# A change to a kernel

A Trainium2 kernel in Tile. Each change is traced through the code before it is run; then its result is given, and at the end why.

## The inputs

From the reference program:

~~~python
D_MODEL = 2048
BATCH = 1
SEQ = 256
DEPTH = 1
NSA_HEADS = 8
NSA_KV_GROUPS = 2
NSA_HEAD_DIM = 128
CMP_LEN = 32
CMP_STRIDE = 16
SLC_BLOCK = 64
SLC_TOPK = 8
WINDOW = 512
WIN_QBLOCK = 128
SLC_QBLOCK = 64
SSD_INNER = D_MODEL
SSD_HEAD_DIM = 64
SSD_HEADS = SSD_INNER // SSD_HEAD_DIM
SSD_GROUPS = 4
SSD_STATE = 128
SSD_CONV = 4
SSD_CHUNK = 128
RET_HEADS = 4
RET_QK_DIM = 128
RET_V_DIM = 256
RET_CHUNK = 128
D_FF = -(-8 * D_MODEL // (3 * 256)) * 256
NSA_Q = NSA_HEADS * NSA_HEAD_DIM
NSA_KV = NSA_KV_GROUPS * NSA_HEAD_DIM
SSD_BC = SSD_GROUPS * SSD_STATE
SSD_CONV_DIM = SSD_INNER + 2 * SSD_BC
RET_QK = RET_HEADS * RET_QK_DIM
RET_V = RET_HEADS * RET_V_DIM
IN_SPLITS = (NSA_Q, 6 * NSA_KV, 3 * NSA_HEADS, SSD_INNER, SSD_CONV_DIM, SSD_HEADS, 2 * RET_QK, RET_V, RET_V, 3 * D_MODEL)
D_IN = sum(IN_SPLITS)
NEG_INF = -1e30
FORCE_SCORE = 1e9
EPS = 1e-6
kernel_name = 'hybrid_nsa_ssd_retention_block'
_first_inputs = setup_inputs
_narrow_inputs = setup_inputs
~~~

The reference program's inputs, by name, type and shape:

~~~text
x: float32 [1, 256, 2048]
norm_mix: float32 [1, 2048]
w_in: float32 [1, 2048, 16952]
cmp_k_pe: float32 [1, 32, 128]
cmp_k_w1: float32 [1, 4096, 128]
cmp_k_w2: float32 [1, 128, 128]
cmp_v_pe: float32 [1, 32, 128]
cmp_v_w1: float32 [1, 4096, 128]
cmp_v_w2: float32 [1, 128, 128]
conv_w: float32 [1, 4, 3072]
conv_b: float32 [1, 3072]
dt_bias: float32 [1, 32]
a_log: float32 [1, 32]
d_skip: float32 [1, 32]
ssd_norm: float32 [1, 2048]
ret_norm: float32 [1, 4, 256]
p_nsa: float32 [1, 1024, 2048]
p_ssd: float32 [1, 2048, 2048]
p_ret: float32 [1, 1024, 2048]
w_out: float32 [1, 2048, 2048]
norm_ffn: float32 [1, 2048]
w_gate: float32 [1, 2048, 5632]
w_up: float32 [1, 2048, 5632]
w_down: float32 [1, 5632, 2048]
norm_final: float32 [2048]
~~~

## The kernel

This version passes the check below. Parts that the changes do not touch are left out, as marked.

~~~python
import math
from collections import deque
from contextlib import ExitStack
import numpy as np
import concourse.bass as bass
import concourse.tile as tile
from concourse import mybir
F32 = mybir.dt.float32
F32R = mybir.dt.float32r
AF = mybir.ActivationFunctionType
OP = mybir.AluOpType
AX = mybir.AxisListType
PSUM = bass.MemoryType.PSUM
DRAM = bass.MemoryType.DRAM
P = 128
D = 2048
S = 256
NT = 2
KD = D // P
D_FF = 5632
KF = D_FF // P
EPS = 1e-6
NEG = -1e32
O_Q, O_KV, O_Z, O_X, O_B, O_C = 0, 1024, 2584, 4632, 6680, 7192
O_RQ, O_RV, O_RG, O_MG = 7736, 8760, 9784, 10808
NSA_SLOPES = [2.0 ** -(i + 1) for i in range(8)]
NCMP = 15
NC2 = 32
CMP_LEN, CMP_STRIDE = 32, 16
def _constants():
# ... lines 31 to 38 left out
    diff = (i[:, None] - i[None, :]).astype(np.float64)
# ... lines 40 to 57 left out
    for names in ([n for n in parts if n not in late + nsa], late, nsa):
        o = 0
        for n in names:
            off[n] = (o, o + parts[n].shape[1])
            o += parts[n].shape[1]
        packed.append(np.ascontiguousarray(np.concatenate([parts[n] for n in names], axis=1)))
    return (*packed, off)
_CST, _CSTR, _CSTN, _COFF = _constants()
_POFF = {}
def _params(i):
    def cols(a, n):
        return np.asarray(a).reshape(n, P).T
    parts = {
        "nmix": cols(i["norm_mix"], 16),
# ... lines 72 to 77 left out
        "vpe": np.asarray(i["cmp_v_pe"])[0].T,
        "dtb": np.broadcast_to(np.asarray(i["dt_bias"]), (P, 32)),
        "alog": np.broadcast_to(np.asarray(i["a_log"]), (P, 32)),
        "dskip": np.broadcast_to(np.asarray(i["d_skip"]), (P, 32)),
    }
    o = 0
    for n, a in parts.items():
        _POFF[n] = (o, o + a.shape[1])
        o += a.shape[1]
    return np.ascontiguousarray(np.concatenate(list(parts.values()), axis=1))
def _build(tc, a):
    nc = tc.nc
    ctx = ExitStack()
    w_in = a["w_in"]
    def pool(name, bufs=1, side=None, space=None, waits="tile"):
        kw = {}
        if space is not None:
            kw["space"] = space
        if side is not None:
            kw["side"] = side
        if space is not DRAM:
            kw["reuse_waits"] = waits
        es = ExitStack()
        p = es.enter_context(tc.tile_pool(name=name, bufs=bufs, **kw))
        return p, es
    cp, _c = pool("const", side="right")
    ctx.enter_context(_c)
    rawp, _c = pool("raw", 4, side="right")
    ctx.enter_context(_c)
    hlp, _c = pool("hl", 4)
    ctx.enter_context(_c)
    ap_, _c = pool("acts")
    ctx.enter_context(_c)
    mp, _c = pool("main", 4, space=PSUM)
    ctx.enter_context(_c)
    xp, _c = pool("aux", 4, space=PSUM)
    ctx.enter_context(_c)
    dp, _c = pool("bounce", 1, space=DRAM)
    ctx.enter_context(_c)
    def act(out, in_, func, **kw):
        nc.scalar.activation(out, in_, func, **kw)
    V = nc.vector
    def aux(name="ax"):
        return xp.tile([P, 512], F32, tag="ax", name=name)
    cst = cp.tile([P, _CST.shape[1]], F32, name="cst")
    prm = cp.tile([P, a["prm"].shape[1]], F32, name="prm")
    with tc.high_priority(offset=100000):
        nc.scalar.dma_start(prm, a["prm"])
    def C(n, of=None):
        lo, hi = _COFF[n]
        return (cst if of is None else of)[:, lo:hi]
    def R(n):
        lo, hi = _POFF[n]
        return prm[:, lo:hi]
    ident = C("ident")
    tri = C("tri")
    mhalf = cp.tile([P, 8], F32, name="mhalf")
    nc.gpsimd.memset(mhalf, -0.5)
    hconv = cp.tile([P, 120], F32, name="hconv")
    def transpose(out, in_):
        n = in_.shape[0]
        nc.tensor.transpose(out, in_, ident[:n, :n])
    def rsqrt(out, in_, scale, eps):
        n = out.shape[1]
        nc.gpsimd.tensor_scalar(out, in_, scale, eps, OP.mult, OP.add)
        nc.gpsimd.tensor_tensor(out, out, mhalf[:, :n], OP.pow)
    urgent, steady, slow = deque(), deque(), deque()
    def pump():
        for q in (urgent, steady, slow):
            if q:
                try:
                    next(q[0])
                except StopIteration:
                    q.popleft()
                return
    def drain(*queues):
        for q in queues:
            while q:
                for _ in q.popleft():
                    pass
    def pause(n):
        for _ in range(n):
            yield
    def stream(xh, xl, K, w, c0, n, evac, tail=0, before=None, fine=False):
        ps = [mp.tile([P, 512], F32, tag="mp", name=f"mp{t}") for t in range(NT)]
        cnt = 0
        held = []
        for kq in range(0, K, 2):
            if before is not None:
                before(kq)
            parts = lambda kq: [slice(0, 1), slice(1, 2)] if fine and kq == 0 else [slice(0, 2)]
            raw = rawp.tile([P, 2, 512], F32, tag="raw", name="raw")
            src = w[kq * P:(kq + 2) * P, c0:c0 + n].rearrange("(k p) c -> p k c", p=P)
            wh = hlp.tile([P, 2, 512], F32R, tag="wh", name="wh")
            wl = hlp.tile([P, 2, 512], F32R, tag="wl", name="wl")
            with tc.high_priority(offset=3000):
                for ks in parts(kq):
                    nc.sync.dma_start(raw[:, ks, :n], src[:, ks, :])
                    act(wh[:, ks, :n], raw[:, ks, :n], AF.Copy)
                    V.tensor_tensor(wl[:, ks, :n], raw[:, ks, :n], wh[:, ks, :n], OP.subtract)
            if kq == K - 4:
                drain(urgent)
            held += [(kq + kk, kk, t, wh, wl) for kk in range(2) for t in range(NT)]
            if kq >= K - 2 * tail and kq < K - 2:
                continue
            if tail and kq == K - 2:
                held.sort(key=lambda e: (e[2], e[0]))
            for k, kk, t, h, l in held:
                ts = slice(t * P, (t + 1) * P)
                o = ps[t][:, :n]
                for i, (xx, ww) in enumerate(((xh, h), (xh, l), (xl, h))):
                    mm = nc.tensor.matmul(o, xx[:, k, ts], ww[:, kk, :n], start=(k == 0 and i == 0),
                                          stop=(k == K - 1 and i == 2))
                    if tail and k >= K - 2 * tail:
                        tc.keep_in_program_order(mm)
                    cnt += 1
                    if cnt % 3 == 0:
                        pump()
                if tail and k == K - 1 and t < NT - 1:
                    evac(t, ps[t][:, :n])
            held = []
        drain(urgent, steady)
        for t in range(NT - 1 if tail else 0, NT):
            evac(t, ps[t][:, :n])
    def to_features(src, c0, scale, s0, dh, dl, k0):
        for b in range(0, 4, 2):
            ps = aux("tf")
            for bb in range(2):
                for t in range(NT):
                    transpose(ps[:, bb * S + t * P: bb * S + (t + 1) * P],
                              src[:, t, c0 + (b + bb) * P: c0 + (b + bb + 1) * P])
                    yield
            for bb in range(2):
                k = k0 + b + bb
                pv = ps[:, bb * S:(bb + 1) * S]
                sv = scale[:, s0 + b + bb: s0 + b + bb + 1]
                act(dh[:, k, :], pv, AF.Copy, scale=sv)
                V.scalar_tensor_tensor(dl[:, k, :], pv, sv, dh[:, k, :], OP.mult, OP.subtract)
    def exchange(pl, src, queue, tag="tq", bufs=1):
        tq = pl.tile([P, 4, 8, 32], F32, tag=tag, name="tq", bufs=bufs)
        st = pl.tile([P, 4, 8, 32], F32, tag="xs", name="st_x", bufs=1)
        for t in range(NT):
            V.transpose(tq.rearrange("p b (f t) q -> p t f b q", t=NT)[:, t], src[:, t, :].rearrange("p (f b q) -> p f b q", f=4, b=4))
        for x in range(4):
            for b in range(4):
                queue.dma_start(st[32 * b:32 * b + 32, x], tq[32 * x:32 * x + 32, b])
        return st
    def quarters(d, k, n):
        return d[:, k:k + n, :].rearrange("p f (t a q) -> p a (f t) q", t=NT, a=4)
    def task_exchange(pl, src, dh, dl, k0, scale=None, gap=24, **kw):
        st = exchange(pl, src, nc.gpsimd, **kw)
        yield from pause(gap)
        oh, ol = quarters(dh, k0, 4), quarters(dl, k0, 4)
        if scale is not None:
            for f in range(4):
                v = st.rearrange("p a (f t) q -> p f a (t q)", f=4)[:, f]
                V.tensor_scalar(v, v, scale[:, f:f + 1], None, OP.mult)
        act(oh, st, AF.Copy)
        V.tensor_tensor(ol, st, oh, OP.subtract)
    uh = ap_.tile([P, KD, S], F32R, tag="ah", name="uh")
    ul = ap_.tile([P, KD, S], F32R, tag="al", name="ul")
    xt_pool, xt_es = pool("xt", side="right")
    xT = xt_pool.tile([P, KD, S], F32, name="xT")
    xsq = xt_pool.tile([P, 2, S], F32, name="xsq")
    xTr = a["xT"].rearrange("(k p) t -> p k t", p=P)
    ones = cp.tile([P, 1], F32, name="ones")
    nc.gpsimd.memset(ones, 1.0)
    idle = xt_pool.tile([P, 384], F32, name="idle")
    V.memset(idle, 0.0)
    warm = cp.tile([P, 1], F32, name="warm")
    def load_x(k, queue):
        queue.dma_start(xT[:, k, :], xTr[:, k, :])
    def use_x(k):
        sv = R("nmix")[:, k:k + 1]
        act(uh[:, k, :], xT[:, k, :], AF.Copy, scale=sv)
        V.scalar_tensor_tensor(ul[:, k, :], xT[:, k, :], sv, uh[:, k, :], OP.mult, OP.subtract)
    def square_x(k):
        if k < 2:
            act(xsq[:, k, :], xT[:, k, :], AF.Square)
        else:
            act(xT[:, k, :], xT[:, k, :], AF.Square)
            V.tensor_tensor(xsq[:, k % 2, :], xsq[:, k % 2, :], xT[:, k, :], OP.add)
    rstd = cp.tile([P, 2], F32, name="rstd")
    hrstd = cp.tile([P, 2], F32, name="hrstd")
    def row_norm(ps):
        for t in range(NT):
            for i in range(2):
                nc.tensor.matmul(ps[:, t:t + 1], xsq[:, i, t * P:(t + 1) * P], ones, start=(i == 0), stop=(i == 1))
        ssq = cp.tile([P, 2], F32, name="ssq")
        V.tensor_copy(ssq, ps[:, 0:2])
        rsqrt(rstd, ssq, 1.0 / D, EPS)
        V.tensor_scalar(hrstd, rstd, 0.5, None, OP.mult)
        V.tensor_scalar(hconv[:, 0:96], R("convw"), 0.5, None, OP.mult)
        V.tensor_scalar(hconv[:, 96:120], R("convb"), 0.5, None, OP.mult)
    def proj(c0, n, evac, **kw):
        stream(uh, ul, KD, w_in, c0, n, evac, **kw)
    nyp, ny_es = pool("nsay")
    cbst = [nyp.tile([P, CMP_LEN // 2, P], F32R, tag=f"yn{i}", name=f"cbst{i}") for i in range(2)]
    bp, b_es = pool("bigT")
    ysh = bp.tile([P, KD, S], F32R, tag="bh", name="ysh")
    ysl = bp.tile([P, KD, S], F32R, tag="bl", name="ysl")
    np1, np1_es = pool("nsa1")
    def evac_to(get, scale=None):
        box = []
        def f(t, ps):
            if not box:
                box.append(get())
            n = ps.shape[1]
            act(box[0][:, t, :n], ps, AF.Copy, scale=(rstd if scale is None else scale)[:, t:t + 1])
        f.box = box
        return f
    def conv_pair(src, c0, ch, dst):
        ps = aux("cv")
        for b in range(2):
            for t in range(NT):
                transpose(ps[:, b * S + t * P: b * S + (t + 1) * P],
                          src[:, t, c0 + b * P: c0 + (b + 1) * P])
                yield
        for b in range(2):
            c = ch + b
            pv = ps[:, b * S:(b + 1) * S]
            d = dst[:, b, :]
            act(d, pv, AF.Identity, scale=hconv[:, 72 + c:73 + c], bias=hconv[:, 96 + c:97 + c])
            for j in range(1, 4):
                wj = hconv[:, (3 - j) * 24 + c:(3 - j) * 24 + c + 1]
                V.scalar_tensor_tensor(d[:, j:], pv[:, :S - j], wj, d[:, j:], OP.mult, OP.add)
        th = sp_.tile([P, 2, S], F32, tag="th", name="th", bufs=2)
        act(th, dst, AF.Tanh)
        V.scalar_tensor_tensor(dst, th, 1.0, dst, OP.add, OP.mult)
    HN = 1056
    hpieces = ((0, 512), (512, 256), (768, 288))
    hps = [[(mp if c == 0 else xp).tile([P, 512], F32, tag="mp" if c == 0 else "ax", name="hp") for _ in range(NT)]
           for c in range(3)]
    with tc.high_priority(offset=90000):
        load_x(0, nc.sync)
        act(warm, ones, AF.Tanh)
        use_x(0)
        pre = hps[2][1]
        for i in range(4):
            nc.tensor.matmul(pre[:, 0:256], idle[:, 0:P], idle[:, P:384], start=True, stop=True)
    for k in range(KD):
        raw = xt_pool.tile([P, HN], F32, tag="hraw", name="hraw", bufs=5)
        wh = xt_pool.tile([P, HN], F32R, tag="hwh", name="hwh", bufs=3)
        wl = xt_pool.tile([P, HN], F32R, tag="hwl", name="hwl", bufs=3)
        with tc.high_priority(offset=3000):
            if k == 0:
                for c0, n in hpieces[:1] + ((512, 544),):
                    nc.sync.dma_start(raw[:, c0:c0 + n], w_in[0:P, O_B + c0:O_B + c0 + n])
                load_x(1, nc.sync)
            else:
                nc.sync.dma_start(raw, w_in[k * P:(k + 1) * P, O_B:O_B + HN])
                if k + 1 < KD:
                    load_x(k + 1, nc.sync)
            if k > 0:
                use_x(k)
            for c0, n in (hpieces[:1] + ((512, 544),) if k < 2 else ((0, HN),)):
                act(wh[:, c0:c0 + n], raw[:, c0:c0 + n], AF.Copy)
                V.tensor_tensor(wl[:, c0:c0 + n], raw[:, c0:c0 + n], wh[:, c0:c0 + n], OP.subtract)
        if k >= 2:
            square_x(k - 2)
        for c, (c0, n) in enumerate(hpieces):
            for t in range(NT):
                ts = slice(t * P, (t + 1) * P)
                for i, (xx, ww) in enumerate(((uh, wh), (uh, wl), (ul, wh))):
                    nc.tensor.matmul(hps[c][t][:, 0:n], xx[:, k, ts], ww[:, c0:c0 + n],
                                     start=(k == 0 and i == 0), stop=(k == KD - 1 and i == 2))
    nc.sync.dma_start(cst, a["cst"])
    for k in (KD - 2, KD - 1):
        square_x(k)
# ... lines 347 to 349 left out
    bt = sp_.tile([P, NT, 512], F32, tag="t4a", name="bt")
    ct = sp_.tile([P, NT, 544], F32, tag="t4b", name="ct")
# ... lines 352 to 354 left out
        c0, n = hpieces[c]
        for t in range(NT):
            act(ct[:, t, c0 - 512:c0 - 512 + n], hps[c][t][:, 0:n], AF.Copy, scale=rstd[:, t:t + 1])
    bc = sp_.tile([P, 8, S], F32, name="bc")
    btok = sp_.tile([P, 4, P], F32, name="btok")
    sm = sp_.tile([P, 10, 64], F32, name="sm")
    def task_b():
        yield from pause(4)
        for c in range(0, 4, 2):
            yield from conv_pair(bt, c * P, 16 + c, bc[:, c:c + 2, :])
        yield from pause(10)
        ps = aux("bk")
        for g in range(4):
            transpose(ps[:, g * P:(g + 1) * P], bc[:, g, 0:P])
            yield
        act(btok, ps.rearrange("p (g n) -> p g n", g=4), AF.Copy)
    steady.append(task_b())
    steady.append(conv_pair(ct, 0, 20, bc[:, 4:6, :]))
    def s64(i):
        return sm[:, i, :]
    def s3(i):
        return sm[:, i, :].rearrange("p (t h) -> p t h", t=NT)
# ... lines 377 to 379 left out
    adram = dp.tile([32, NT, P], F32, name="adram")
    def task_dt():
# ... lines 382 to 397 left out
        ps = aux("acum")
# ... lines 399 to 404 left out
        act_t = sp_.tile([32, NT, P], F32, name="act_t")
# ... lines 406 to 410 left out
    def h8(v):
        return v.rearrange("p (h q) -> p h q", h=8)
    def b64(v):
        return v.unsqueeze(2).broadcast_to([P, 8, 64])
    erows, ys, zs = {}, {}, {}
    def task_decay(g):
        hs = slice(8 * g, 8 * g + 8)
        erow = erows[g] = sp_.tile([P, 8, NT, P], F32, tag="e8", name="erow", bufs=2)
# ... lines 419 to 421 left out
        ps = aux("cb")
# ... lines 423 to 426 left out
        cbm = sp_.tile([P, NT, P], F32, tag="cbm", name="cbm")
# ... lines 428 to 446 left out
    def task_x(g, xg):
        hs = slice(8 * g, 8 * g + 8)
        erow = erows[g]
        xc = sp_.tile([P, 4, S], F32, tag="xc", name="xc")
# ... lines 451 to 453 left out
        xdt = sp_.tile([P, NT, 512], F32, tag="xdt", name="xdt")
        y = ys[g] = sp_.tile([P, NT, 512], F32, tag="y", name="y")
        xw = sp_.tile([P, 512], F32, tag="xw", name="xw")
# ... lines 457 to 466 left out
        ps = aux("st")
        nc.tensor.matmul(ps, btok[:, g, :], xw, start=True, stop=True)
        yield
        prev = sp_.tile([P, 512], F32, tag="prev", name="prev")
# ... lines 471 to 478 left out
        ps = aux("yo")
        nc.tensor.matmul(ps, bc[:, 4 + g, P:S], prev, start=True, stop=True)
        yield
        yo = sp_.tile([P, 512], F32, tag="prev", name="yo")
        V.tensor_tensor(h8(yo), h8(ps), b64(eac[:, hs]), OP.mult)
        V.tensor_tensor(y[:, 1, :], y[:, 1, :], yo, OP.add)
    def task_z(g, zg):
        y = ys[g]
        sq = sp_.tile([P, 4], F32, tag="sq", name="sq")
        for t in range(NT):
            th = sp_.tile([P, 512], F32, tag="th", name="thz", bufs=2)
# ... lines 490 to 497 left out
    for g in range(4):
        steady.append(task_decay(g))
        ev = evac_to(lambda: sp_.tile([P, NT, 512], F32, tag="t4a", name="xg"))
        proj(O_X + 512 * g, 512, ev)
        steady.append(task_x(g, ev.box[0]))
        ev = evac_to(lambda: sp_.tile([P, NT, 512], F32, tag="t4b", name="zg"), hrstd)
        proj(O_Z + 512 * g, 512, ev)
        steady.append(task_z(g, ev.box[0]))
    n4 = lambda nm: (lambda: np1.tile([P, NT, 512], F32, tag="n4", name=nm, bufs=2))
# ... lines 507 to 511 left out
    merged = mpool.tile([P, NT, D], F32, name="merged")
    gp, g_es = pool("mgate", side="right")
    np2, np2_es = pool("nsa2", side="right")
    NK = 2 * S + 16
    kTh = np2.tile([P, 2, NK], F32R, name="kTh")
    kTl = np2.tile([P, 2, NK], F32R, name="kTl")
    vth = np2.tile([P, NT, 2, S], F32R, name="vth")
    vtl = np2.tile([P, NT, 2, S], F32R, name="vtl")
    gates = np2.tile([P, NT, 24], F32, name="gates")
    blk = {}
    for b in range(2):
        blk[b] = np2.tile([P, CMP_LEN, NC2], F32, tag="bp", name=f"blk{b}", bufs=2)
    vch = np2.tile([P, 2, P], F32R, name="vch")
    vcl = np2.tile([P, 2, P], F32R, name="vcl")
    cstn = np2.tile([P, _CSTN.shape[1]], F32, name="cstn")
    nc.gpsimd.dma_start(cstn, a["cstn"])
    pcz = np2.tile([P, 4, P], F32, name="pcz")
    cscr = np2.tile([P, 2, NK], F32, tag="w1", name="cscr", bufs=2).rearrange("p a b -> p (a b)")
    hs, w2, uz = (cscr[:, i * S:(i + 1) * S].rearrange("p (b e) -> p b e", b=2) for i in range(3))
    u = cscr[:, 3 * S:4 * S].rearrange("p (i n) -> p i n", i=4)
    fold = cscr[:, 4 * S:4 * S + NC2]
    def split(dh, dl, src):
        act(dh, src, AF.Copy)
        V.tensor_tensor(dl, src, dh, OP.subtract)
    def mm3(out, lh, ll, rh, rl, start=True, stop=True):
        nc.tensor.matmul(out, lh, rh, start=start, stop=False)
        yield
        nc.tensor.matmul(out, lh, rl, start=False, stop=False)
        yield
        nc.tensor.matmul(out, ll, rh, start=False, stop=stop)
        yield
# ... lines 543 to 567 left out
    def task_compress():
# ... lines 569 to 571 left out
        ps = aux("c1")
        for q in range(8):
            raw = rawp.tile([P, 4, 2, P], F32, tag="raw", name="craw")
            wh = hlp.tile([P, 4, 2 * P], F32R, tag="wh", name="cwh")
            wl = hlp.tile([P, 4, 2 * P], F32R, tag="wl", name="cwl")
# ... lines 577 to 606 left out
        ps = aux("c2")
# ... lines 608 to 616 left out
        ps = aux("kt")
# ... lines 618 to 629 left out
    box = {}
    def evac_v(t, b, ps):
        act(vth[:, t, b, :], ps, AF.Copy, scale=rstd[:, t:t + 1])
        V.scalar_tensor_tensor(vtl[:, t, b, :], ps, rstd[:, t:t + 1], vth[:, t, b, :], OP.mult, OP.subtract)
    def evac_ks(t, ps):
        if t == 0:
            box["ks"] = n4("ks")()
        act(box["ks"][:, t, 0:S], ps[:, 0:S], AF.Copy, scale=rstd[:, t:t + 1])
        evac_v(t, 0, ps[:, S:2 * S])
# ... lines 639 to 644 left out
    def evac_vw(t, ps):
        evac_v(t, 1, ps[:, 0:S])
        act(gates[:, t, :], ps[:, S:S + 24], AF.Tanh, scale=hrstd[:, t:t + 1])
        V.tensor_scalar(gates[:, t, :], gates[:, t, :], 1.0, 0.5, OP.add, OP.mult)
    proj(O_KV + 1280, 280, evac_vw)
    qT = {}
    def task_q(g, q):
        qT[g] = [np2.tile([P, 4, S], F32R, tag=n, name=n) for n in ("qTh", "qTl")]
# ... lines 653 to 664 left out
    def task_attend(g, t):
        nk = (t + 1) * P
        qs = slice(t * P, (t + 1) * P)
        gt = gates[:, t, 12 * g:12 * g + 12].rearrange("p (j b) -> p j b", j=4)
        st = np2.tile([P, 4, 12], F32, tag="st", name="st", bufs=2)
# ... lines 670 to 673 left out
        for j in range(4):
            h = 4 * g + j
            if j % 2 == 0:
                pt = np2.tile([P, 2, NK], F32, tag="w1", name="pt", bufs=2)
# ... lines 678 to 684 left out
        def wide(i, j=None):
            v = pts[i]
            ap = [list(v.ap[0]), [NK, 2], [nk + 16, 2], [1, nk]]
            w = bass.AP(tensor=v.tensor, offset=v.offset, ap=ap)
            return w if j is None else w[:, j]
# ... lines 690 to 709 left out
        ps = aux("pcT")
# ... lines 711 to 713 left out
        pT = np2.tile([P, 2, 512], F32R, tag="bp", name="pcT", bufs=2)
        split(pT[:, 0, :], pT[:, 1, :], ps)
        todo = [(vch[:, g, :], vcl[:, g, :], pT[:, 0, :], pT[:, 1, :])]
        for b in range(2):
            for kb in range(t + 1):
# ... lines 719 to 723 left out
                pT = np2.tile([P, 2, 512], F32R, tag="bp", name="pT", bufs=2)
# ... lines 725 to 732 left out
    def nsa_queries(g):
        ev = evac_to(n4("q"))
        proj(O_Q + 512 * g, 512, ev)
        steady.append(task_q(g, ev.box[0]))
        for t in range(NT):
            slow.append(task_attend(g, t))
    ynh = nyp.tile([P, 8, S], F32R, tag="yn0", name="ynh")
    ynl = nyp.tile([P, 8, S], F32R, tag="yn1", name="ynl")
    nsa_queries(0)
    def merge(b, yh, yl, K, w, after=None, chunks=range(4)):
        for c in chunks:
            cs = slice(c * 512, (c + 1) * 512)
            box = []
            def ev_gate(t, ps):
                if not box:
                    box.append(gp.tile([P, NT, 512], F32, tag="gt", name="gt"))
                act(box[0][:, t, :], ps, AF.Tanh, scale=hrstd[:, t:t + 1])
            proj(O_MG + b * D + c * 512, 512, ev_gate)
            gt = box[0]
            def ev_p(t, ps):
                if b == 1:
                    V.scalar_tensor_tensor(merged[:, t, cs], gt[:, t, :], 1.0, ps, OP.add, OP.mult)
                else:
                    V.scalar_tensor_tensor(gt[:, t, :], gt[:, t, :], 1.0, ps, OP.add, OP.mult)
                    nc.gpsimd.tensor_tensor(merged[:, t, cs], merged[:, t, cs], gt[:, t, :], OP.add)
            stream(yh, yl, K, w, c * 512, 512, ev_p)
            if after is not None:
                after(c)
    merge(1, ysh, ysl, KD, a["p_ssd"], chunks=(0,))
    drain(slow)
    nsa_queries(1)
    merge(1, ysh, ysl, KD, a["p_ssd"], chunks=(1, 2, 3))
    drain(slow)
    np2_es.close()
    np1_es.close()
    b_es.close()
    ryp, ry_es = pool("rety")
    yrh = ryp.tile([P, 8, S], F32R, name="yrh")
    yrl = ryp.tile([P, 8, S], F32R, name="yrl")
    rp, r_es = pool("ret")
    cstr = rp.tile([P, _CSTR.shape[1]], F32, name="cstr")
    nc.gpsimd.dma_start(cstr, a["cstr"])
    rqT = rp.tile([P, 4, S], F32, name="rqT")
    rkT = rp.tile([P, 4, S], F32, name="rkT")
    qdT = rp.tile([P, 4, P], F32, name="qdT")
    kd = rp.tile([P, 4, P], F32, name="kd")
    rv = rp.tile([P, NT, 1024], F32, name="rv")
    rg = rp.tile([P, NT, 1024], F32, name="rg")
    yy = rp.tile([P, NT, 1024], F32, name="yy")
    rq = rp.tile([P, NT, 512], F32, tag="r4", name="rq", bufs=2)
    rk = rp.tile([P, NT, 512], F32, tag="r4", name="rk", bufs=2)
    def task_rt(src, dst):
        yield from pause(3)
        for hp in range(2):
# ... lines 787 to 792 left out
            pv = ps.rearrange("p (j l) -> p j l", j=2)
            act(dst[:, 2 * hp:2 * hp + 2, :], pv, AF.Copy)
            if src is rq:
                V.tensor_tensor(qdT[:, 2 * hp:2 * hp + 2, :], pv[:, :, P:S],
                                C("qdec", cstr).rearrange("p (h l) -> p h l", h=4)[:, 2 * hp:2 * hp + 2, :], OP.mult)
        if src is rk:
            V.tensor_tensor(kd, rk[:, 0, :].rearrange("p (h d) -> p h d", h=4),
                            C("kdec", cstr).unsqueeze(2).broadcast_to([P, 4, P]), OP.mult)
    def task_ret(heads):
        yield from pause(3)
        for h in heads:
            vs = slice(h * 256, (h + 1) * 256)
            ps = aux("rs")
            for t in range(NT):
                ts = slice(t * P, (t + 1) * P)
                nc.tensor.matmul(ps[:, ts], rkT[:, h, ts], rqT[:, h, ts], start=True, stop=True)
                yield
            sT = rp.tile([P, NT, P], F32, tag="sT", name="sT", bufs=2)
            V.tensor_tensor(sT, ps[:, 0:S].rearrange("p (t l) -> p t l", t=NT),
                            C("dmat", cstr)[:, h * P:(h + 1) * P].unsqueeze(1).broadcast_to([P, NT, P]), OP.mult)
            ps = aux("rp")
            nc.tensor.matmul(ps[:, 0:256], kd[:, h, :], rv[:, 0, vs], start=True, stop=True)
            yield
            rprev = rp.tile([P, 256], F32, tag="rprev", name="rprev", bufs=2)
            act(rprev, ps[:, 0:256], AF.Copy)
            yield from pause(4)
            ps = aux("ry")
            nc.tensor.matmul(ps[:, 0:256], sT[:, 0, :], rv[:, 0, vs], start=True, stop=True)
            yield
            nc.tensor.matmul(ps[:, 256:512], sT[:, 1, :], rv[:, 1, vs], start=True, stop=False)
            yield
            nc.tensor.matmul(ps[:, 256:512], qdT[:, h, :], rprev, start=False, stop=True)
            yield
            bn = rp.tile([P, NT, 10], F32, tag="bn", name="bn", bufs=2)
            for t in range(NT):
                V.bn_stats(bn[:, t, 0:6], ps[:, t * 256:(t + 1) * 256])
                V.bn_aggr(bn[:, t, 6:8], bn[:, t, 0:6])
                rsqrt(bn[:, t, 8:9], bn[:, t, 7:8], 1.0, EPS)
                V.tensor_scalar(yy[:, t, vs], ps[:, t * 256:(t + 1) * 256], bn[:, t, 6:7], bn[:, t, 8:9],
                                OP.subtract, OP.mult)
    def task_rg(c):
        cs = slice(c * 512, (c + 1) * 512)
        for t in range(NT):
            th = rp.tile([P, 512], F32, tag="rth", name="rth", bufs=2)
            act(th, rg[:, t, cs], AF.Tanh)
            V.scalar_tensor_tensor(rg[:, t, cs], th, 1.0, rg[:, t, cs], OP.add, OP.mult)
            V.tensor_tensor(yy[:, t, cs], yy[:, t, cs], rg[:, t, cs], OP.mult)
        yield from task_exchange(rp, yy[:, :, cs], yrh, yrl, 4 * c, R("retn")[:, 4 * c:4 * c + 4])
    proj(O_RQ, 512, evac_to(lambda: rq))
    steady.append(task_rt(rq, rqT))
    proj(O_RQ + 512, 512, evac_to(lambda: rk))
    steady.append(task_rt(rk, rkT))
    for c in range(2):
        proj(O_RV + 512 * c, 512, evac_to(lambda: rv[:, :, c * 512:(c + 1) * 512]))
        steady.append(task_ret((2 * c, 2 * c + 1)))
    for c in range(2):
        proj(O_RG + 512 * c, 512, evac_to(lambda: rg[:, :, c * 512:(c + 1) * 512], hrstd))
        steady.append(task_rg(c))
    merge(0, ynh, ynl, 8, a["p_nsa"])
    r_es.close()
    mtp, mt_es = pool("mT")
    mh = mtp.tile([P, KD, S], F32R, name="mh")
    ml = mtp.tile([P, KD, S], F32R, name="ml")
    def task_merged(c):
        if c < 3:
            yield from pause(2)
            yield from task_exchange(mtp, merged[:, :, c * 512:(c + 1) * 512], mh, ml, c * 4)
            return
        yield from pause(6)
        for t in range(NT):
# ... lines 863 to 866 left out
            pv = ps.rearrange("p (b q) -> p b q", b=4)
            o = (slice(None), slice(4 * c, 4 * c + 4), slice(t * P, (t + 1) * P))
            act(mh[o], pv, AF.Copy)
            V.tensor_tensor(ml[o], pv, mh[o], OP.subtract)
    merge(2, yrh, yrl, 8, a["p_ret"],
          after=lambda c: urgent.append(task_merged(c)))
    fh = ap_.tile([P, KD, S], F32R, tag="ah", name="fh")
    fl = ap_.tile([P, KD, S], F32R, tag="al", name="fl")
    sq2 = cp.tile([P, NT, 4], F32, name="sq2")
    r2 = cp.tile([P, 3, NT], F32, name="r2")
    xres = a["x"].rearrange("(t p) c -> p t c", p=P)
    box = {}
    def open_x2():
        g_es.close()
        m_es.close()
        x2p, box["x2es"] = pool("x2", side="right")
        box["x2"] = x2p.tile([P, NT, D], F32, name="x2")
        for c in range(4):
            nc.gpsimd.dma_start(box["x2"][:, :, c * 512:(c + 1) * 512], xres[:, :, c * 512:(c + 1) * 512])
        box["tmp"], box["tmpes"] = pool("ftmp", side="right")
    def task_f(c):
        if c < 3:
            yield from pause(2)
            yield from task_exchange(box["tmp"], box["x2"][:, :, c * 512:(c + 1) * 512], fh, fl, c * 4,
                                     R("nffn")[:, 4 * c:4 * c + 4], tag="hb", bufs=2)
        else:
            yield from pause(4)
            yield from to_features(box["x2"], c * 512, R("nffn"), c * 4, fh, fl, c * 4)
    for c in range(4):
        cs = slice(c * 512, (c + 1) * 512)
        def ev_o(t, ps):
            if c == 0 and t == 0:
                open_x2()
            x2 = box["x2"]
            V.scalar_tensor_tensor(x2[:, t, cs], ps, 0.5, x2[:, t, cs], OP.mult, OP.add)
            jk = box["tmp"].tile([P, 512], F32, tag="jk", name="jk", bufs=2)
            act(jk, x2[:, t, cs], AF.Square, accum_out=sq2[:, t, c:c + 1])
        stream(mh, ml, KD, a["w_out"], c * 512, 512, ev_o)
        urgent.append(task_f(c))
    x2, tmp_p, x2_es, tmp_es = box["x2"], box["tmp"], box["x2es"], box["tmpes"]
    V.tensor_reduce(r2[:, 0, :], sq2, AX.X, OP.add)
    rsqrt(r2[:, 0, :], r2[:, 0, :], 1.0 / D, EPS)
    V.tensor_scalar(r2[:, 1, :], r2[:, 0, :], 0.5, None, OP.mult)
    V.tensor_tensor(r2[:, 2, :], r2[:, 0, :], r2[:, 1, :], OP.mult)
    mt_es.close()
    ry_es.close()
    ny_es.close()
    hp_, h_es = pool("hT")
    hh = hp_.tile([P, KF, S], F32R, name="hh")
    hl = hp_.tile([P, KF, S], F32R, name="hl")
    def task_hidden(hb, i):
        yield from pause(2)
        yield from task_exchange(tmp_p, hb, hh, hl, 4 * i, tag="hb", bufs=2)
    for i in range(11):
        hbox = []
        def ev_g(t, ps):
            if not hbox:
                hbox.append(tmp_p.tile([P, NT, 512], F32, tag="hb", name="hb", bufs=2))
            th = tmp_p.tile([P, 512], F32, tag="jk", name="fth", bufs=2)
            act(th, ps, AF.Tanh, scale=r2[:, 1, t:t + 1])
            V.scalar_tensor_tensor(hbox[0][:, t, :], th, 1.0, ps, OP.add, OP.mult)
        stream(fh, fl, KD, a["w_gate"], i * 512, 512, ev_g)
        hb = hbox[0]
        def ev_u(t, ps):
            V.scalar_tensor_tensor(hb[:, t, :], hb[:, t, :], r2[:, 2, t:t + 1], ps, OP.mult, OP.mult)
        stream(fh, fl, KD, a["w_up"], i * 512, 512, ev_u)
        urgent.append(task_hidden(hb, i))
    nfb = ap_.tile([P, D], F32, tag="ah", name="nfb")
    nc.gpsimd.dma_start(nfb, a["norm_final"].broadcast_to([P, D]))
    sq3 = cp.tile([P, NT, 4], F32, name="sq3")
    r3 = cp.tile([P, NT], F32, name="r3")
    outr = a["out"].rearrange("(t p) c -> p t c", p=P)
    for c in range(4):
        cs = slice(c * 512, (c + 1) * 512)
        def ev_d(t, ps):
            xv, rc = x2[:, t, cs], r3[:, t:t + 1]
            jk = tmp_p.tile([P, 512], F32, tag="jk", name="jk3", bufs=2)
            if c < 3:
                V.tensor_tensor(xv, xv, ps, OP.add)
                act(jk, xv, AF.Square, accum_out=sq3[:, t, c:c + 1])
                V.tensor_tensor(xv, xv, nfb[:, cs], OP.mult)
                if c == 2:
                    V.tensor_reduce(rc, sq3[:, t, 0:3], AX.X, OP.add)
                    V.tensor_scalar(rc, rc, 1.0 / D, EPS, OP.mult, OP.add)
                return
            with tc.high_priority(offset=6000):
                for i in range(2):
                    hs = slice(i * 256, (i + 1) * 256)
                    V.tensor_tensor(xv[:, hs], xv[:, hs], ps[:, hs], OP.add)
                    act(jk[:, hs], xv[:, hs], AF.Square, accum_out=sq3[:, t, 2 + i:3 + i])
                V.tensor_tensor(sq3[:, t, 2:3], sq3[:, t, 2:3], sq3[:, t, 3:4], OP.add)
                V.scalar_tensor_tensor(rc, sq3[:, t, 2:3], 1.0 / D, rc, OP.mult, OP.add)
                nc.gpsimd.tensor_tensor(rc, rc, mhalf[:, 0:1], OP.pow)
                for q in range(4):
                    qs = slice(q * 512, (q + 1) * 512)
                    if q == 3:
                        V.scalar_tensor_tensor(x2[:, t, qs], x2[:, t, qs], rc, nfb[:, qs], OP.mult, OP.mult)
                    elif q == 1:
                        act(x2[:, t, qs], x2[:, t, qs], AF.Copy, scale=rc)
                    else:
                        V.tensor_scalar(x2[:, t, qs], x2[:, t, qs], rc, None, OP.mult)
                    (nc.scalar if q == 1 else nc.sync).dma_start(outr[:, t, qs], x2[:, t, qs])
        stream(hh, hl, KF, a["w_down"], c * 512, 512, ev_d, tail=3 if c == 3 else 0)
    h_es.close()
    tmp_es.close()
    x2_es.close()
    ctx.close()
def _arrays(i):
    i = {k: np.asarray(v) for k, v in i.items()}
    arr = {"x": i["x"][0], "xT": i["x"][0].T, "prm": _params(i), "cst": _CST, "cstr": _CSTR, "cstn": _CSTN, "norm_final": i["norm_final"].reshape(1, D)}
    for n in ("w_in", "cmp_k_w1", "cmp_k_w2", "cmp_v_w1", "cmp_v_w2", "p_nsa", "p_ssd", "p_ret",
              "w_out", "w_gate", "w_up", "w_down"):
        arr[n] = i[n][0]
    return {n: np.ascontiguousarray(v) for n, v in arr.items()}
def kernel(**inputs):
    import concourse.bacc as bacc
    from concourse.bass_utils import run_bass_kernel_spmd
    nc = bacc.Bacc("TRN2", target_bir_lowering=False, num_devices=1)
    arrays, aps = {}, {}
    for n, v in _arrays(inputs).items():
        arrays[f"in_{n}_dram"] = v
        aps[n] = nc.dram_tensor(f"in_{n}_dram", v.shape, mybir.dt.from_np(v.dtype), kind="ExternalInput").ap()
    aps["out"] = nc.dram_tensor("out_0_dram", (S, D), F32, kind="ExternalOutput").ap()
    with tile.TileContext(nc, schedule_with_timeline_sim=True) as tc:
        _build(tc, aps)
    r = run_bass_kernel_spmd(nc, [arrays], core_ids=[0])
    return np.asarray(r.results[0]["out_0_dram"]).reshape(1, S, D)
~~~

## The check

Each version is built for the chip and then run in the instruction-level simulator with its race detector on. The run must end, and the outputs must be finite and agree with the reference within bounds. A version can fail by a data race, a semaphore race, a deadlock, NaN or inf, wrong values, a read of memory that it has not written, or a refusal by the build. The simulator fills memory that was never written with NaN and refuses most reads of bytes that still belong to an earlier tile. Tile gives a tile its slot at its first write; tiles of one tag take their slots in the order in which the code first writes them, while other ready work may be reordered; a deadlock over slots is found when the kernel is built.

## Change 1, to the kernel above

~~~diff
--- before.py
+++ after.py
@@ -199,6 +199,131 @@
         drain(urgent, steady)
         for t in range(NT - 1 if tail else 0, NT):
             evac(t, ps[t][:, :n])
+    def stream_pair(xh, xl, K, srcs, cps, mps, order, X, capture, evac, tail=0):
+        names = ("c11", "c12", "c21", "c22")
+        C = [cps.tile([P, 512], F32, tag="mp" if cps is mp else "ax", name=n) for n in names]
+        M = [mps.tile([P, 512], F32, tag="mp" if mps is mp else "ax", name=n) for n in ("m1", "m5", "m6", "m7")] if X else []
+        todo = {}
+        last_s = max((n for n, j in enumerate(order) if j in X), default=-1)
+        uses = []
+        for n, j in enumerate(order):
+            if j in X:
+                uses += ["c11", "m1", "c12", "m5", "m7", "m6", "c21"]
+            else:
+                uses += [c for c in names for _ in range(2)]
+        left = {n: uses.count(n) for n in set(uses)}
+        total = dict(left)
+        bank = dict(zip(names + ("m1", "m5", "m6", "m7"), C + M))
+        cnt = [0]
+        def prod(o, ah, al, bh, bl, fixed=False):
+            first, last = left[o] == total[o], left[o] == 1
+            left[o] -= 1
+            for i, (xx, ww) in enumerate(((ah, bh), (ah, bl), (al, bh))):
+                mm = nc.tensor.matmul(bank[o], xx, ww, start=first and i == 0, stop=last and i == 2)
+                if fixed:
+                    tc.keep_in_program_order(mm)
+                cnt[0] += 1
+                if cnt[0] % 3 == 0:
+                    pump()
+        def halves(h, l, v):
+            act(h, v, AF.Copy)
+            V.tensor_tensor(l, v, h, OP.subtract)
+        def a_(j, t, kk):
+            return [v[:, 2 * j + kk, t * P:(t + 1) * P] for v in (xh, xl)]
+        def load(j, c):
+            w, c0 = srcs[c]
+            r = rawp.tile([P, 2, 512], F32, tag="raw", name="raw")
+            nc.sync.dma_start(r, w[2 * j * P:(2 * j + 2) * P, c0:c0 + 512].rearrange("(k p) c -> p k c", p=P))
+            return r
+        def tiles():
+            return [hlp.tile([P, 2, 512], F32R, tag=t, name=t) for t in ("wh", "wl")]
+        for n, j in enumerate(order[:len(order) - tail]):
+            with tc.high_priority(offset=3000):
+                ra, rb = load(j, 0), load(j, 1)
+                h1, l1 = tiles()
+                halves(h1, l1, ra)
+                h2, l2 = tiles()
+                if j in X:
+                    halves(h2[:, 1], l2[:, 1], rb[:, 1])
+                    V.tensor_tensor(ra[:, 0], ra[:, 0], rb[:, 0], OP.add)
+                    V.tensor_tensor(rb[:, 0], rb[:, 0], rb[:, 1], OP.add)
+                    V.tensor_tensor(rb[:, 1], rb[:, 1], ra[:, 0], OP.add)
+                    h4, l4 = tiles()
+                    halves(h4, l4, rb)
+                    V.tensor_tensor(ra[:, 1], ra[:, 1], rb[:, 1], OP.add)
+                    h3, l3 = tiles()
+                    halves(h3, l3, ra)
+                else:
+                    halves(h2, l2, rb)
+            if j in X:
+                x3, x5, x6, x7 = X[j]
+                prod("m1", *a_(j, 0, 0), h1[:, 0], l1[:, 0])
+                prod("c11", *a_(j, 0, 1), h1[:, 1], l1[:, 1])
+                prod("c12", *x3, h2[:, 1], l2[:, 1])
+                prod("m7", *x7, h4[:, 0], l4[:, 0])
+                prod("m6", *x6, h4[:, 1], l4[:, 1])
+                prod("m5", *x5, h3[:, 0], l3[:, 0])
+                prod("c21", *a_(j, 1, 1), h3[:, 1], l3[:, 1])
+                if n == last_s:
+                    capture(*M)
+            else:
+                for c, (h, l) in enumerate(((h1, l1), (h2, l2))):
+                    for kk in range(2):
+                        for t in range(NT):
+                            prod(f"c{t + 1}{c + 1}", *a_(j, t, kk), h[:, kk], l[:, kk])
+            if n == len(order) - 4:
+                drain(urgent)
+        for c in range(2 if tail else 0):
+            held = []
+            for n, j in enumerate(order[len(order) - tail:]):
+                with tc.high_priority(offset=3000):
+                    r = load(j, c)
+                    h, l = tiles()
+                    halves(h, l, r)
+                for kk in range(2):
+                    held += [(t, n, kk, a_(j, t, kk), h, l) for t in range(NT)]
+                if c == 0:
+                    for t, _, kk_, x, h, l in held:
+                        prod(f"c{t + 1}1", *x, h[:, kk_], l[:, kk_])
+                    held = []
+            for t, _, kk_, x, h, l in sorted(held, key=lambda e: e[:3]):
+                prod(f"c{t + 1}2", *x, h[:, kk_], l[:, kk_], fixed=True)
+                if t == 0 and left["c12"] == 0:
+                    evac(0, 1, bank["c12"])
+            if c == 0:
+                for t in range(NT):
+                    evac(t, 0, bank[f"c{t + 1}1"])
+        drain(urgent, steady)
+        if tail:
+            evac(1, 1, bank["c22"])
+        else:
+            for t in range(NT):
+                for c in range(2):
+                    evac(t, c, bank[f"c{t + 1}{c + 1}"])
+    def block_sums(xh, xl, j0, n, pl, ah, al):
+        def blk(v, t, kk):
+            return v.rearrange("p (j k) s -> p j k s", k=2)[:, j0:j0 + n, kk, t * P:(t + 1) * P]
+        def put(i, v):
+            act(ah[:, :, i, :], v, AF.Copy)
+            V.tensor_tensor(al[:, :, i, :], v, ah[:, :, i, :], OP.subtract)
+        def new():
+            return pl.tile([P, n, P], F32, tag="jk", name="bs", bufs=3)
+        def diff(a_, b_):
+            d, e = new(), new()
+            V.tensor_tensor(d, blk(xh, *a_), blk(xh, *b_), OP.subtract)
+            V.tensor_tensor(e, blk(xl, *a_), blk(xl, *b_), OP.subtract)
+            V.tensor_tensor(d, d, e, OP.add)
+            return d
+        v = diff((1, 0), (1, 1))
+        put(1, v)
+        for i, b_, op in ((2, (0, 0), OP.subtract), (0, (0, 1), OP.add)):
+            u = new()
+            V.tensor_tensor(u, v, blk(xh, *b_), op)
+            V.tensor_tensor(u, u, blk(xl, *b_), op)
+            put(i, u)
+            v = u
+        put(3, diff((0, 0), (1, 0)))
+        return {j0 + k: tuple((ah[:, k, i, :], al[:, k, i, :]) for i in range(4)) for k in range(n)}
     def to_features(src, c0, scale, s0, dh, dl, k0):
         for b in range(0, 4, 2):
             ps = aux("tf")
@@ -899,7 +1024,7 @@
                 open_x2()
             x2 = box["x2"]
             V.scalar_tensor_tensor(x2[:, t, cs], ps, 0.5, x2[:, t, cs], OP.mult, OP.add)
-            jk = box["tmp"].tile([P, 512], F32, tag="jk", name="jk", bufs=2)
+            jk = box["tmp"].tile([P, 512], F32, tag="jk", name="jk", bufs=3)
             act(jk, x2[:, t, cs], AF.Square, accum_out=sq2[:, t, c:c + 1])
         stream(mh, ml, KD, a["w_out"], c * 512, 512, ev_o)
         urgent.append(task_f(c))
@@ -922,7 +1047,7 @@
         def ev_g(t, ps):
             if not hbox:
                 hbox.append(tmp_p.tile([P, NT, 512], F32, tag="hb", name="hb", bufs=2))
-            th = tmp_p.tile([P, 512], F32, tag="jk", name="fth", bufs=2)
+            th = tmp_p.tile([P, 512], F32, tag="jk", name="fth", bufs=3)
             act(th, ps, AF.Tanh, scale=r2[:, 1, t:t + 1])
             V.scalar_tensor_tensor(hbox[0][:, t, :], th, 1.0, ps, OP.add, OP.mult)
         stream(fh, fl, KD, a["w_gate"], i * 512, 512, ev_g)
@@ -931,42 +1056,74 @@
             V.scalar_tensor_tensor(hb[:, t, :], hb[:, t, :], r2[:, 2, t:t + 1], ps, OP.mult, OP.mult)
         stream(fh, fl, KD, a["w_up"], i * 512, 512, ev_u)
         urgent.append(task_hidden(hb, i))
-    nfb = ap_.tile([P, D], F32, tag="ah", name="nfb")
-    nc.gpsimd.dma_start(nfb, a["norm_final"].broadcast_to([P, D]))
+    X = {}
+    xs_h, xs_l = (ap_.tile([P, 8, 4, P], F32R, tag=t_, name=n_) for t_, n_ in (("ah", "xsh"), ("al", "xsl")))
+    for i in (0, 4):
+        X.update(block_sums(hh, hl, i, 4, tmp_p, xs_h[:, i:i + 4], xs_l[:, i:i + 4]))
+    drain(urgent)
+    nfbs = [tmp_p.tile([P, D // 2], F32, tag="hb", name=f"nfb{i}", bufs=2) for i in range(2)]
     sq3 = cp.tile([P, NT, 4], F32, name="sq3")
     r3 = cp.tile([P, NT], F32, name="r3")
     outr = a["out"].rearrange("(t p) c -> p t c", p=P)
-    for c in range(4):
+    def nf(c):
+        return nfbs[c // 2][:, (c % 2) * 512:(c % 2 + 1) * 512]
+    def ev_d(c, t, ps):
         cs = slice(c * 512, (c + 1) * 512)
-        def ev_d(t, ps):
-            xv, rc = x2[:, t, cs], r3[:, t:t + 1]
-            jk = tmp_p.tile([P, 512], F32, tag="jk", name="jk3", bufs=2)
-            if c < 3:
-                V.tensor_tensor(xv, xv, ps, OP.add)
-                act(jk, xv, AF.Square, accum_out=sq3[:, t, c:c + 1])
-                V.tensor_tensor(xv, xv, nfb[:, cs], OP.mult)
-                if c == 2:
-                    V.tensor_reduce(rc, sq3[:, t, 0:3], AX.X, OP.add)
-                    V.tensor_scalar(rc, rc, 1.0 / D, EPS, OP.mult, OP.add)
-                return
-            with tc.high_priority(offset=6000):
-                for i in range(2):
-                    hs = slice(i * 256, (i + 1) * 256)
-                    V.tensor_tensor(xv[:, hs], xv[:, hs], ps[:, hs], OP.add)
-                    act(jk[:, hs], xv[:, hs], AF.Square, accum_out=sq3[:, t, 2 + i:3 + i])
-                V.tensor_tensor(sq3[:, t, 2:3], sq3[:, t, 2:3], sq3[:, t, 3:4], OP.add)
-                V.scalar_tensor_tensor(rc, sq3[:, t, 2:3], 1.0 / D, rc, OP.mult, OP.add)
-                nc.gpsimd.tensor_tensor(rc, rc, mhalf[:, 0:1], OP.pow)
-                for q in range(4):
-                    qs = slice(q * 512, (q + 1) * 512)
-                    if q == 3:
-                        V.scalar_tensor_tensor(x2[:, t, qs], x2[:, t, qs], rc, nfb[:, qs], OP.mult, OP.mult)
-                    elif q == 1:
-                        act(x2[:, t, qs], x2[:, t, qs], AF.Copy, scale=rc)
-                    else:
-                        V.tensor_scalar(x2[:, t, qs], x2[:, t, qs], rc, None, OP.mult)
-                    (nc.scalar if q == 1 else nc.sync).dma_start(outr[:, t, qs], x2[:, t, qs])
-        stream(hh, hl, KF, a["w_down"], c * 512, 512, ev_d, tail=3 if c == 3 else 0)
+        xv, rc = x2[:, t, cs], r3[:, t:t + 1]
+        jk = tmp_p.tile([P, 512], F32, tag="jk", name="jk3", bufs=3)
+        if c < 3:
+            V.tensor_tensor(xv, xv, ps, OP.add)
+            act(jk, xv, AF.Square, accum_out=sq3[:, t, c:c + 1])
+            V.tensor_tensor(xv, xv, nf(c), OP.mult)
+            if c == 2:
+                V.tensor_reduce(rc, sq3[:, t, 0:3], AX.X, OP.add)
+                V.tensor_scalar(rc, rc, 1.0 / D, EPS, OP.mult, OP.add)
+            return
+        with tc.high_priority(offset=6000):
+            for i in range(2):
+                hs = slice(i * 256, (i + 1) * 256)
+                V.tensor_tensor(xv[:, hs], xv[:, hs], ps[:, hs], OP.add)
+                act(jk[:, hs], xv[:, hs], AF.Square, accum_out=sq3[:, t, 2 + i:3 + i])
+            V.tensor_tensor(sq3[:, t, 2:3], sq3[:, t, 2:3], sq3[:, t, 3:4], OP.add)
+            V.scalar_tensor_tensor(rc, sq3[:, t, 2:3], 1.0 / D, rc, OP.mult, OP.add)
+            nc.gpsimd.tensor_tensor(rc, rc, mhalf[:, 0:1], OP.pow)
+            for q in range(4):
+                qs = slice(q * 512, (q + 1) * 512)
+                if q == 3:
+                    V.scalar_tensor_tensor(x2[:, t, qs], x2[:, t, qs], rc, nf(3), OP.mult, OP.mult)
+                elif q == 1:
+                    act(x2[:, t, qs], x2[:, t, qs], AF.Copy, scale=rc)
+                else:
+                    V.tensor_scalar(x2[:, t, qs], x2[:, t, qs], rc, None, OP.mult)
+                (nc.scalar if q == 1 else nc.sync).dma_start(outr[:, t, qs], x2[:, t, qs])
+    def spread(first, std, fast, last):
+        mid = std[first:len(std) - last]
+        out = std[:first]
+        for n, j in enumerate(fast):
+            out += [j] + mid[n * len(mid) // len(fast):(n + 1) * len(mid) // len(fast)]
+        return out + std[len(std) - last:]
+    for c in (0, 2):
+        def capture(m1, m5, m6, m7):
+            x = [[x2[:, t, (c + n) * 512:(c + n + 1) * 512] for n in range(2)] for t in range(NT)]
+            u, f = (tmp_p.tile([P, 512], F32, tag="jk", name=n, bufs=3) for n in ("u", "m5s"))
+            act(u, m1, AF.Copy)
+            act(f, m5, AF.Copy)
+            V.tensor_tensor(x[0][0], x[0][0], m1, OP.add)
+            V.tensor_tensor(u, u, m6, OP.add)
+            V.tensor_tensor(x[0][1], x[0][1], f, OP.add)
+            V.tensor_tensor(x[0][1], x[0][1], u, OP.subtract)
+            V.tensor_tensor(u, u, m7, OP.add)
+            V.tensor_tensor(x[1][0], x[1][0], u, OP.add)
+            V.tensor_tensor(x[1][1], x[1][1], f, OP.add)
+            V.tensor_tensor(x[1][1], x[1][1], u, OP.subtract)
+        if c == 0:
+            for i in range(2):
+                nc.gpsimd.dma_start(nfbs[i], a["norm_final"][:, i * (D // 2):(i + 1) * (D // 2)].broadcast_to([P, D // 2]))
+        std = list(range(8, KF // 2))
+        fast = list(range(8))
+        order = spread(5, std, fast, 2) if c == 0 else spread(1, std, fast, 3)
+        stream_pair(hh, hl, KF, [(a["w_down"], c * 512), (a["w_down"], c * 512 + 512)], *((mp, xp) if c == 0 else (xp, mp)),
+                    order, X, capture, lambda t, n, ps: ev_d(c + n, t, ps), tail=3 if c else 0)
     h_es.close()
     tmp_es.close()
     x2_es.close()
~~~

### Trace

1. Hunks, in order.
- `stream_pair`: four banks c11..c22 and four banks m1, m5, m6, m7 from tags "mp" and "ax"; tags "raw", "wh", "wl".
- `block_sums`: reads `hh`, `hl`; scratch on tag "jk"; writes `xs_h`, `xs_l`.
- `jk` in `ev_o` and `fth` in `ev_g`: tag "jk" goes from bufs 2 to 3.
- `nfb` leaves tag "ah" for two tiles on tag "hb"; `xs_h`, `xs_l` take "ah", "al".
- `ev_d` gains the argument c; `spread`, `capture` and two `stream_pair` calls replace four `stream` calls.

2. Weight sums. Write aTK for the activation block of token tile T, row block K, and bKC for the weight block. `ra` = (b11, b21), `rb` = (b12, b22). `h1` = (b11, b21), `h2[:, 1]` = b22. The adds give `ra[:, 0]` = b11+b12, `rb[:, 0]` = b12+b22, `rb[:, 1]` = b11+b12+b22. So `h4` = (b12+b22, b11+b12+b22) and `h3` = (b11+b12, sum of all four). `h2[:, 0]` is never written on this branch; the only read is `h2[:, 1], l2[:, 1]`. The in-place adds follow the `halves` reads of the same tiles, which Tile orders.

3. Activation sums. `put(1)` = a21−a22 = x5. `put(2)` = a21−a22−a11 = x6. `put(0)` = x6+a12 = x3. `put(3)` = a11−a21 = x7. The tuple is unpacked as `x3, x5, x6, x7`, indices 0..3, which matches. Each term uses both `xh` and `xl`.

4. Does the recombination give the product?
- c11: bank a12·b21 plus m1 = a11·b11. Correct.
- c12: m5−m1−m6 = a11·b12 + a11·b22 − (a21−a22)·b22; the bank adds x3·b22, leaving a11·b12 + a12·b22.
- c21: m1+m6+m7 = a21·b11 − a22·(b11+b12+b22); the bank adds a22·(all four), leaving a21·b11 + a22·b21.
- c22: m5 − (m1+m6+m7) = a21·b12 + a22·b22, and the branch adds nothing to bank c22.
`capture` adds exactly these: x[0][1] subtracts `u` before `u += m7`, x[1][0] and x[1][1] use it after.

5. Orders. `std` = 8..21, 14 entries. c=0: first 8..12, `mid` = 13..19, last 20, 21; slices `mid[0:0]`, `[0:1]`, … `[6:7]` cover all 7. c=2: first 8, `mid` = 9..18, slices `[0:1]` … `[8:10]`, last 19, 20, 21, the tail. Both orders hold 22 distinct pairs, 44 = KF row blocks.

6. Start and stop flags. `total`: c11, c12, c21 = 8+28 = 36; c22 = 28; each m = 8. The tail spends two uses of each c name for each j (2 kk), as `uses` counted. `start=first and i == 0` fires once per bank. The Trainium skill (PSUM — Partial Sum Buffer) warns that a second opening matmul in a shared bank clears another group's bits; here each group owns a whole [P, 512] fp32 bank.

7. PSUM slots. Can eight live banks lock up? Call 1 takes 4 "mp" and 4 "ax", all slots. The queued tasks were drained, and `task_hidden` takes no `aux` tile in any case. The last `w_up` pair of "mp" tiles is freed by `ev_u`, traced earlier. Call 2 puts C on "ax", freed by call 1's `capture`, and M on "mp", freed by call 1's four evacuations. Those need only `x2`, "jk", `nfbs`, none produced by call 2. No cycle.

8. SBUF slots. A fast step holds h1, h2, h4, h3: four "wh" and four "wl", equal to bufs 4. Each earlier tile is released by matmuls of the previous step, which need nothing later. "raw": two per step out of four. The tail at c=1 holds three tiles. "jk": `diff` holds d, e; `u` then needs only `v` alive; at most three. `capture` holds two. Every "jk" tile of `tmp_p` now says bufs=3 and is 2048 B.

9. Tag "hb". `drain(urgent)` runs `task_hidden(hb, 10)`: `tq` takes the second slot while `hb` lives, and `hh[:, 40:44]` is written before pairs 20, 21 read it. The `nfbs` DMAs are traced later, each 4096 B, the slot size; they wait on `hb` (freed by the transposes) and `tq` (freed by the exchange DMAs), neither of which needs `nfbs`. `block_sums` runs before that drain but reads only k = 0..15, written by chunks 0..3. `xs_h`, `xs_l` are 8·4·128·4 = 16384 B, the size of `fh`, `fl`, whose last reader is the final `w_up` stream.

10. Evacuation order. `capture` runs at `last_s`, before any evacuation of its call, so the squares in `ev_d` see full sums. Call 1: `ev_d(0|1, t)` writes `sq3[:, t, 0:2]`. Tail c=0: `held` is emptied after each j, then `ev_d(2, t)` writes `sq3[:, t, 2]` and `rc`. Tail c=1: sorted by (t, n, kk), `left["c12"] == 0` is true once, at the sixth t=0 entry, giving `ev_d(3, 0)`; `ev_d(3, 1)` follows. `nf(3)` = `nfbs[1][:, 512:1024]`, columns 1536..2047. The lambdas are called while c still holds its value.

11. Operands. Each VectorE op in `capture` has at most one PSUM input (m1, m6, m7); m5 comes through `f`. ScalarE and VectorE both read m1's bank, and Tile serialises two engines on one bank. No GpSimd op touches PSUM. All matmul operands are F32R tiles written by `act` or the subtraction. Two F32R inputs to an F32 output in `diff` is a new combination; the Trainium skill does not say that it is refused or allowed. The removed streams carried no explicit waits; `stream_pair` keeps their `drain(urgent)`, and the one in step 9 comes before it.

12. SBUF space in the last phase, per partition: hl 32768, acts 32768, hT 90112, raw 16384, x2 16384, ftmp 8192+4096+6144 = 18432; total 206848 B, against about 212992 B. That leaves 6144 B for "const", against 8192 before. Visible there: `hconv` 480 B, `ident` and `tri` 1024 B, ten small tiles, and at least 576 B of `prm`. The widths in `_constants` and `_params` are left out, so the total cannot be closed; the printed parts fit.

13. Weighing. The algebra, group counts, slot counts and first writes all close. Rounding grows by sums of up to four blocks, kept as high and low halves, and by the additions and subtractions of whole products in `capture`. Open risks are the 2048 B growth near the SBUF limit and the F32R operand mix, both build refusals that no printed line forces. The riskiest new access is the full use of four "wh" slots and eight banks, closed by `pool("hl", 4)` and the swap `(mp, xp) if c == 0 else (xp, mp)`. The version is expected to pass.

Verdict before the run: it passes the check (chance of passing: 76 in 100).

### Result

The version passed the check.

## Why change 1 passed

A near version deadlocked:

~~~text
DeadlockException: Deadlock detected!
Tile nfb1_12536 (needed by I-12540, InstDMACopy from kernel.py::1108) is waiting for a slot of tag 'hb' of pool 'ftmp' (bufs=2); all of that tag's slots are held by hb_12330, nfb0_12535.
Tile wh_13475 (needed by I-13477, InstActivation from kernel.py::118) is waiting for a slot of tag 'wh' (without tag= or offset=, a tile's tag is its name) of pool 'hl' (bufs=4); all of that tag's slots are held by wh_13379, wh_13383, wh_13415, wh_13419.
[cut]
~~~

From that version to this one (the hunks that bear on the fault; 3 others are left out):

~~~diff
--- before.py
+++ after.py
@@ -1049,4 +1061,5 @@
     for i in (0, 4):
         X.update(block_sums(hh, hl, i, 4, tmp_p, xs_h[:, i:i + 4], xs_l[:, i:i + 4]))
+    drain(urgent)
     nfbs = [tmp_p.tile([P, D // 2], F32, tag="hb", name=f"nfb{i}", bufs=2) for i in range(2)]
     sq3 = cp.tile([P, NT, 4], F32, name="sq3")
~~~

The most fragile place is tag "hb" of pool `ftmp` (bufs=2), now shared by `hb`, the exchange tile `tq` and both `nfbs`. The rule is Tile's, as stated under the check: a slot is given at first write, and tiles of one tag are first written in code order.

After the last `w_up` stream, `task_hidden(hb, 10)` is still queued, and `hb` is freed only by the transposes that write `tq`. The added `drain(urgent)` traces them before the `nfbs` DMAs. `tq` takes the second slot, `hb` is released, and the exchange DMAs release `tq`.

The near version lacks that line. nfb0 took the free slot and nfb1 waited, as the message says: "held by hb_12330, nfb0_12535". `tq` queues behind nfb1, so `hb` is never freed. The original kernel kept `nfb` on tag "ah", outside this contest.

The "wh" wait is likely a consequence. The holders wh_13379 and wh_13415 lie 36 apart, which matches one standard step (6 tiles, 2 DMAs, 4 splitting ops, 24 matmuls). They are likely pairs 20 and 21 of the first call, whose matmuls read `hh[:, 40:44]`, written only from that exchange. That deadlock was found at build time, so no program existed.

The seven-product recombination in `capture` is exact algebra, not an approximation.

The trace in hindsight. Step 9 decided it: it tied `drain(urgent)` to `tq` taking its "hb" slot before the `nfbs` DMAs, the order that the near version broke. The pass settles both open doubts of step 13 for the build: the F32R inputs in `diff` are accepted, and "const" fits beside the other pools of the last phase (the 6144 B figure itself rests on an approximate limit). Step 12 rested on the left-out widths of `_constants` and `_params` and said so. Step 13 named the four "wh" slots and eight banks as the riskiest access; the run shows that the "hb" order was a live risk. A chip run is not run.

To carry over. When a long-lived tile moves onto a tag with few slots, check in code order that every still-queued task that needs a slot of that tag to free an earlier tile is traced before the new tile's first write.
